# A change to a kernel

A Trainium2 kernel in Tile. Each change is traced through the code before it is run; then its result is given, and at the end why.

## The inputs

From the reference program:

~~~python
D_MODEL = 1024
BATCH = 1
SEQ = 1024
DEPTH = 2
GRID_W = 64
EPS = 1e-6
ROPE_THETA = 10000.0
Q_BLOCK = 128
MLA_HEADS = 6
MLA_NOPE = 64
MLA_ROPE = 32
MLA_V = 64
MLA_QK = MLA_NOPE + MLA_ROPE
Q_LORA = 256
KV_LORA = 128
MLA_WIDTH = MLA_HEADS * MLA_V
NA_HEADS = 6
NA_DIM = 64
NA_WIDTH = NA_HEADS * NA_DIM
NA_KR_MAX = 8
NA_KC = 16
DIFF_HEADS = 4
DIFF_QK = 32
DIFF_V = 2 * DIFF_QK
DIFF_WIDTH = DIFF_HEADS * DIFF_V
MIX_WIDTH = MLA_WIDTH + NA_WIDTH + DIFF_WIDTH
IN_SIZES = (Q_LORA, KV_LORA, MLA_ROPE, 3 * NA_WIDTH, 3 * DIFF_WIDTH, MLA_WIDTH, NA_WIDTH, DIFF_WIDTH)
N_IN = sum(IN_SIZES)
IN_SPLITS = tuple(sum(IN_SIZES[:i + 1]) for i in range(len(IN_SIZES) - 1))
kernel_name = "hybrid_mla_natten_diff_encoder"
_drawn_inputs = setup_inputs
def setup_inputs(seed: int = 0) -> dict:
    key = jax.random.key(seed)
    ks = jax.random.split(key, 24)
    f32 = jnp.float32
    L = DEPTH
    def nrm(k, shape, s):
        return jax.random.normal(k, shape, f32) * s
    def gain(k, shape):
        return 1.0 + 0.05 * jax.random.normal(k, shape, f32)
    return {
        "x": jax.random.normal(ks[0], (BATCH, SEQ, D_MODEL), f32),
        "c": jax.random.normal(ks[1], (BATCH, D_MODEL), f32),
        "ada_w": nrm(ks[2], (L, D_MODEL, 3 * D_MODEL), 0.5 * D_MODEL ** -0.5),
        "ada_b": nrm(ks[3], (L, 3 * D_MODEL), 0.02),
        "norm_g": gain(ks[4], (L, D_MODEL)),
        "w_in": nrm(ks[5], (L, D_MODEL, N_IN), D_MODEL ** -0.5),
        "q_lat_g": gain(ks[6], (L, Q_LORA)),
        "w_uq": nrm(ks[7], (L, Q_LORA, MLA_HEADS * MLA_QK), Q_LORA ** -0.5),
        "kv_lat_g": gain(ks[8], (L, KV_LORA)),
        "w_ukv": nrm(ks[9], (L, KV_LORA, MLA_HEADS * (MLA_NOPE + MLA_V)), KV_LORA ** -0.5),
        "mla_q_g": gain(ks[10], (L, MLA_QK)),
        "mla_k_g": gain(ks[11], (L, MLA_QK)),
        "na_q_g": gain(ks[12], (L, NA_DIM)),
        "na_k_g": gain(ks[13], (L, NA_DIM)),
        "na_rpb": nrm(ks[14], (L, NA_HEADS, 2 * NA_KR_MAX - 1, 2 * NA_KC - 1), 0.1),
        "diff_q_g": gain(ks[15], (L, DIFF_QK)),
        "diff_k_g": gain(ks[16], (L, DIFF_QK)),
        "lam_q1": nrm(ks[17], (L, DIFF_QK), 0.1),
        "lam_k1": nrm(ks[18], (L, DIFF_QK), 0.1),
        "lam_q2": nrm(ks[19], (L, DIFF_QK), 0.1),
        "lam_k2": nrm(ks[20], (L, DIFF_QK), 0.1),
        "subln_g": gain(ks[21], (L, DIFF_V)),
        "w_out": nrm(ks[22], (L, MIX_WIDTH, D_MODEL), MIX_WIDTH ** -0.5),
    }
def setup_inputs(seed=0):
    import zlib
    import numpy as np
    out = dict(_drawn_inputs(seed))
    spreads = {}
    factors = {'ada_b': 4.734,
     'norm_g': 7.898,
     'q_lat_g': 8.0,
     'w_uq': 4.107,
     'kv_lat_g': 8.0,
     'mla_q_g': 8.0,
     'mla_k_g': 8.0,
     'na_q_g': 8.0,
     'na_k_g': 8.0,
     'na_rpb': 8.0,
     'diff_q_g': 8.0,
     'diff_k_g': 8.0,
     'lam_q1': 8.0,
     'lam_k1': 8.0,
     'lam_q2': 8.0,
     'lam_k2': 8.0,
     'subln_g': 8.0}
    for name, (base, spread) in spreads.items():
        noise = np.random.default_rng([zlib.crc32(name.encode()), seed]).standard_normal(out[name].shape)
        drawn = base * np.exp(spread * noise) if base else spread * noise
        out[name] = __import__('jax').numpy.asarray(drawn.astype(out[name].dtype))
    for name, factor in factors.items():
        out[name] = (out[name] * factor).astype(out[name].dtype)
    return out
~~~

## The kernel

This version passes the check below. Parts that the changes do not touch are left out, as marked.

~~~python
import math
from contextlib import ExitStack
import numpy as np
import concourse.bass as bass
import concourse.tile as tile
from concourse import mybir
from concourse.masks import make_identity
from concourse._compat import with_exitstack
F32 = mybir.dt.float32
F32R = mybir.dt.float32r
AF = mybir.ActivationFunctionType
ALU = mybir.AluOpType
AX = mybir.AxisListType
S = 1024
D = 1024
NT = 8
EPS = 1e-6
NEG = -1.0e30
N_IN = 3360
C_LAT, C_NA, C_DIFF, C_GATE = 0, 416, 1568, 2336
MLA_H, NA_H, DIFF_H = 6, 6, 4
HOOK_LEAD = 4
NA_CHUNKS = [(0, 4), (0, 4), (0, 5), (1, 5), (2, 5), (3, 5), (4, 4), (4, 4)]
# ... lines 24 to 55 left out
):
    nc = tc.nc
    V, A, G, PE = nc.vector, nc.scalar, nc.gpsimd, nc.tensor
    taps = taps or {}
    A.preload_act_table_set("natural_log_exp_and_others")
    cp = ctx.enter_context(tc.tile_pool(name="cp", bufs=1))
    bp = ctx.enter_context(tc.tile_pool(name="bp", bufs=1))
    ps_s = ctx.enter_context(tc.tile_pool(name="ps_s", bufs=2, space=bass.MemoryType.PSUM))
    ps_1 = ctx.enter_context(tc.tile_pool(name="ps_1", bufs=2, space=bass.MemoryType.PSUM))
    dp = ctx.enter_context(tc.tile_pool(name="dp", bufs=1, space=bass.MemoryType.DRAM))
    xmid = dp.tile([S, D], F32, name="xmid")
    rpb_rep = dp.tile([depth * NA_H, 15, 64, 127], F32, name="rpb_rep")
    count = [0]
    def T(pool, tag, shape, dt=F32, bufs=1):
        count[0] += 1
        return pool.tile(shape, dt, tag=tag, name=f"{tag}_{count[0]}", bufs=bufs)
    class Ring:
        def __init__(self, views):
            self.views, self.i = views, 0
        def __call__(self):
            self.i += 1
            return self.views[(self.i - 1) % len(self.views)]
    def pbig(dt=F32):
        return T(bp, "Pb", [128, 4096], dt)
    def cut(t, *spans):
        return Ring([t[:, a:b] for a, b in spans])
    def rawtile(shape, dt=F32):
        return T(bp, "raw", shape, dt, bufs=2)
    def psS():
        return T(ps_s, "S", [128, 1024], F32, bufs=2)
    def psT():
        return T(ps_1, "T", [128, 512], F32, bufs=3)
    def psO():
        return T(ps_1, "O", [128, 512], F32, bufs=1)
    def f(ap):
        return ap.bitcast(F32)
    def tap(name, ap):
        if name in taps:
            nc.sync.dma_start(taps[name], ap)
    def copy_act(o, i, scale=1.0):
        A.activation(o, i, AF.Copy, scale=scale)
    ident = T(cp, "ident", [128, 128])
# ... lines 98 to 111 left out
    csb = T(cp, "csb", [128, 8])
    nc.sync.dma_start(csb, c.rearrange("o (p k) -> (o p) k", k=8))
    ssb = T(cp, "ssb", [128, 8])
    A.activation(ssb, csb, AF.Exp, scale=-1.0)
    V.tensor_scalar(ssb, ssb, 1.0, 3.0e38, ALU.add, ALU.min)
    V.reciprocal(ssb, ssb)
    V.tensor_mul(ssb, ssb, csb)
    x0 = [T(bp, t, [128, 3, 1024]) for t in ("n1q", "n1k", "n1v")]
    x0 = [x0[i // 3][:, i % 3] for i in range(8)]
    R = T(bp, "R", [128, 16384], F32R)
    hT = R.rearrange("p (th k l n) -> p th k l n", th=2, k=8, l=2)
    forms = R[:, 0:8192].rearrange("p (s n) -> p s n", s=8)
    PT = R[:, 8192:16384].rearrange("p (l k n) -> p l k n", l=2, k=8)
    pb0 = pbig()
    ring0 = cut(pb0, (0, 1024), (1024, 2048), (2048, 3072), (3072, 4096))
    vT, mod = [], []
    for l in range(depth):
        vr = ring0()[0:40, 0:128]
        G.memset(vr, 0.0)
        rows = [
            (0, ada_b[l].rearrange("(a b) -> a b", b=128)),
            (24, norm_g[l].rearrange("(a b) -> a b", b=128)),
# ... lines 134 to 143 left out
        pv = psT()
# ... lines 145 to 156 left out
    def ada_block(l, j0, nb, raw, eng):
        n = nb * 128
        src = ada_w[l].rearrange("(p k) n -> p k n", k=8)[:, :, j0 * 128:j0 * 128 + n]
        nc.sync.dma_start(raw, src)
        acc = T(cp, "acc", [128, 128]) if nb == 1 else ring0()[:, 0:256]
        eng.tensor_scalar(acc[:, 0:n], raw[:, 0], ssb[:, 0:1], None, ALU.mult)
        for k in range(1, 8):
            eng.scalar_tensor_tensor(acc[:, 0:n], raw[:, k], ssb[:, k:k + 1], acc[:, 0:n], ALU.mult, ALU.add)
        pm = psT()
        for b in range(nb):
            PE.matmul(pm[:, b:b + 1], acc[:, b * 128:(b + 1) * 128], one, start=True, stop=True)
        V.tensor_tensor(mod[l][:, j0:j0 + nb], pm[:, 0:nb], vT[l][:, j0:j0 + nb], ALU.add)
    def ada_late(l, j):
        raw = T(cp, "t4", [128, 8, 128])
        ada_block(l, j, 1, raw, V)
    AT = [T(cp, f"AT{l}", [128, 8]) for l in range(depth)]
    def ada_scale(l):
        V.scalar_tensor_tensor(AT[l], mod[l][:, 8:16], 1.0, vT[l][:, 24:32], ALU.add, ALU.mult)
    def rstd_newton(dst, ss, n, width):
        w = T(cp, "t2", [128, 640])
        v, y, t = w[:, 0:width], w[:, 128:128 + width], w[:, 256:256 + width]
        V.tensor_scalar(v, ss, 1.0 / n, EPS, ALU.mult, ALU.add)
        A.activation(y, v, AF.Ln)
        A.activation(y, y, AF.Exp, scale=-0.5)
        V.tensor_tensor(t, y, y, ALU.mult)
        V.tensor_tensor(t, t, v, ALU.mult)
        V.tensor_scalar(t, t, -0.5, 1.5, ALU.mult, ALU.add)
        V.tensor_tensor(dst, y, t, ALU.mult)
    def norm_tile(l, tt, xt, xr, hbuf):
        h = hbuf.rearrange("p (k n) -> p k n", k=8)
        st = T(cp, "st", [128, 8], bufs=2)
        A.activation(h, xt.rearrange("p (k n) -> p k n", k=8), AF.Square, accum_out=st[:, 0:1])
        V.tensor_scalar(st[:, 1:2], st[:, 0:1], 1.0 / D, EPS, ALU.mult, ALU.add)
        A.activation(st[:, 2:3], st[:, 1:2], AF.Ln)
        A.activation(st[:, 2:3], st[:, 2:3], AF.Exp, scale=-0.5)
        V.scalar_tensor_tensor(st[:, 3:4], st[:, 2:3], st[:, 1:2], st[:, 2:3], ALU.mult, ALU.mult)
        V.tensor_scalar(st[:, 3:4], st[:, 3:4], -0.5, 1.5, ALU.mult, ALU.add)
        V.tensor_tensor(st[:, 4:5], st[:, 2:3], st[:, 3:4], ALU.mult)
        V.tensor_scalar(xr, xt, st[:, 4:5], None, ALU.mult)
        ps = psS().rearrange("p (k n) -> p k n", k=8)
        for k in range(8):
            PE.transpose(ps[:, k], xr[:, k * 128:(k + 1) * 128], ident)
        for k in range(8):
            A.activation(h[:, k], ps[:, k], AF.Identity, bias=mod[l][:, k:k + 1], scale=AT[l][:, k:k + 1])
        th, tq = tt // 4, tt % 4
        hi = hT[:, th, :, 0, tq * 128:(tq + 1) * 128]
        lo = hT[:, th, :, 1, tq * 128:(tq + 1) * 128]
        V.tensor_copy(hi, h)
        V.tensor_tensor(lo, h, f(hi), ALU.subtract)
    for tt in range(8):
        nc.scalar.dma_start(x0[tt], x_t[tt])
    araw = T(bp, "n2", [128, 4, 8, 256])
    for i, j0 in enumerate((8, 10, 12, 14, 0, 2, 4, 6)):
        ada_block(0, j0, 2, araw[:, i % 4], V)
    ada_scale(0)
    for tt in range(8):
        norm_tile(0, tt, x0[tt], x0[tt], ring0())
    ropet = T(cp, "rope", [128, 8, 32])
    nc.sync.dma_start(ropet, rope)
    cmask = T(cp, "cmask", [128, 64])
    nc.sync.dma_start(cmask, colmask)
    late = [(0, j) for j in range(16, 24)] + [(1, j) for j in range(24) if depth > 1]
    def late_step():
        if late:
            ada_late(*late.pop(0))
    for l in range(depth):
        lam_init = 0.8 - 0.6 * math.exp(-0.3 * l)
        if l > 0:
            while late:
                late_step()
        Wsg = T(bp, "sg", [128, 8, 1024], F32R)
        Wpb = pbig(F32R).rearrange("p (s n) -> p s n", s=4)
        piece = Ring([Wsg[:, i] for i in range(8)] + [Wpb[:, i] for i in range(4)])
        gpiece = Ring([Wpb[:, i] for i in range(4)])
        def load_chunk(c0, n):
            pieces = []
            for kp in range(4):
                raw = rawtile([128, 2, 512])
                src = w_in[l, kp * 256:(kp + 1) * 256, c0:c0 + n].rearrange("(k p) n -> p k n", p=128)
                nc.sync.dma_start(raw[:, :, 0:n], src)
                for kk in range(2):
                    p = piece()
                    V.tensor_copy(p[:, 0:n], raw[:, kk, 0:n])
                    G.tensor_tensor(p[:, 512:512 + n], raw[:, kk, 0:n], f(p[:, 0:n]), ALU.subtract)
                    pieces.append(p)
            return pieces
        def proj_chunk(c0, n, evict):
            pieces = load_chunk(c0, n)
            for tt in range(8):
                th, tq = tt // 4, tt % 4
                ps = psT()[:, 0:n]
                for k in range(8):
                    hi = hT[:, th, k, 0, tq * 128:(tq + 1) * 128]
                    lo = hT[:, th, k, 1, tq * 128:(tq + 1) * 128]
                    PE.matmul(ps, hi, pieces[k][:, 0:n], start=(k == 0), stop=False)
                    PE.matmul(ps, hi, pieces[k][:, 512:512 + n], start=False, stop=False)
                    PE.matmul(ps, lo, pieces[k][:, 0:n], start=False, stop=(k == 7))
                evict(tt, ps)
                late_step()
        def sumsq(ps, n, dsts):
            sq = T(cp, "t2", [128, 640])
            A.activation(sq[:, 0:n], ps, AF.Square)
            for lo_, hi_, w, dst in dsts:
                V.tensor_reduce(dst, sq[:, lo_:hi_].rearrange("p (g w) -> p g w", w=w), AX.X, ALU.add)
        n2 = T(bp, "n2", [128, 8, 1184])
        st_lat = T(cp, "st_lat", [128, 3, 8])
        def ev_lat(tt, ps):
            V.tensor_copy(n2[:, tt, 0:416], ps)
            sumsq(ps, 416, [(0, 256, 256, st_lat[:, 0, tt:tt + 1]),
                            (256, 384, 128, st_lat[:, 1, tt:tt + 1]),
                            (384, 416, 32, st_lat[:, 2, tt:tt + 1])])
# ... lines 268 to 272 left out
        def ev_dqk(tt, ps):
            V.tensor_copy(n2[:, tt, 416:928], ps)
            sumsq(ps, 512, [(0, 512, 32, st_d[:, tt])])
        proj_chunk(C_DIFF, 512, ev_dqk)
        rs_d = T(cp, "rs_d", [128, 8, 16])
        rstd_newton(rs_d.rearrange("p a b -> p (a b)"), st_d.rearrange("p a b -> p (a b)"), 32, 128)
        def rope_table(dst, gain, scale):
            cosb, sinb = ropet[:, :, 0:16], ropet[:, :, 16:32]
            for i, (tb, col, s) in enumerate(((cosb, 0, scale), (cosb, 16, scale), (sinb, 0, scale), (sinb, 16, -scale))):
                gcol = gain[:, col:col + 16].unsqueeze(1).to_broadcast([128, 8, 16])
                V.scalar_tensor_tensor(dst[:, :, i * 16:(i + 1) * 16], tb, s, gcol, ALU.mult, ALU.mult)
        def rope_apply(eng, dst, src, tb, tmp, shape):
            m = shape
            cb = tb[:, :, 0:32].unsqueeze(2).to_broadcast([128, 8, m, 32])
            sb = tb[:, :, 32:64].unsqueeze(2).to_broadcast([128, 8, m, 32])
            t1, t2 = tmp
            eng.tensor_tensor(t1, src, cb, ALU.mult)
            eng.tensor_tensor(t2, src, sb, ALU.mult)
            eng.tensor_tensor(dst[..., 0:16], t1[..., 0:16], t2[..., 16:32], ALU.add)
            eng.tensor_tensor(dst[..., 16:32], t1[..., 16:32], t2[..., 0:16], ALU.add)
        sc = T(bp, "n1v", [128, 3, 1024])
        dtab = [sc[:, 0, i * 512:(i + 1) * 512].rearrange("p (t n) -> p t n", t=8) for i in range(2)]
        grow = T(cp, "grow", [128, 2, 32])
# ... lines 296 to 306 left out
        def ev_dv(tt, ps):
            copy_act(n2[:, tt, 928:1184], ps)
        proj_chunk(C_DIFF + 512, 256, ev_dv)
        nq = T(bp, "n1q", [128, 8, 384])
        nk = T(bp, "n1k", [128, 8, 384])
        nv = T(bp, "n1v", [128, 8, 384])
        st_n = T(cp, "st_n", [128, 8, 12])
        rs_n = T(cp, "rs_n", [128, 8, 12])
        def ev_nq(tt, ps):
            V.tensor_copy(nq[:, tt], ps)
            sumsq(ps, 384, [(0, 384, 64, st_n[:, tt, 0:6])])
        def ev_nk(tt, ps):
            V.tensor_copy(nk[:, tt], ps)
            sumsq(ps, 384, [(0, 384, 64, st_n[:, tt, 6:12])])
        def ev_nv(tt, ps):
            copy_act(nv[:, tt], ps)
# ... lines 323 to 329 left out
        for i in range(6):
            src = (nq, nk)[i // 3][:, :, (i % 3) * 128:(i % 3 + 1) * 128].rearrange("p t (h d) -> p t h d", h=2)
            G.tensor_tensor(src, src, rs_n[:, :, 2 * i:2 * i + 2].unsqueeze(3).to_broadcast([128, 8, 2, 64]), ALU.mult)
        sg = T(bp, "sg", [128, 8, 1024])
        for j in range(8):
            raw = rawtile([128, 8, 128])
            c0 = C_GATE + j * 128
            nc.sync.dma_start(raw, w_in[l, :, c0:c0 + 128].rearrange("(k p) n -> p k n", p=128))
            wg = []
            for half in range(2):
                w = gpiece().rearrange("p (l k n) -> p l k n", l=2, k=4)
                V.tensor_copy(w[:, 0], raw[:, half * 4:half * 4 + 4])
                G.tensor_tensor(w[:, 1], raw[:, half * 4:half * 4 + 4], f(w[:, 0]), ALU.subtract)
                wg.append(w)
            for th in range(2):
                ps = psT()
                for k in range(8):
                    w = wg[k // 4]
                    PE.matmul(ps, w[:, 0, k % 4], hT[:, th, k, 0], start=(k == 0), stop=False)
                    PE.matmul(ps, w[:, 0, k % 4], hT[:, th, k, 1], start=False, stop=False)
                    PE.matmul(ps, w[:, 1, k % 4], hT[:, th, k, 0], start=False, stop=(k == 7))
                g = sg[:, j, th * 512:(th + 1) * 512]
                A.activation(g, ps, AF.Exp, scale=-1.0)
                V.tensor_scalar(g, g, 1.0, 1.0e18, ALU.add, ALU.min)
                A.activation(g, g, AF.Ln)
                A.activation(g, g, AF.Exp, scale=-1.0)
                if j >= 6:
                    V.scalar_tensor_tensor(g, ps, vT[l][:, 42:43], g, ALU.mult, ALU.mult)
                else:
                    V.tensor_tensor(g, ps, g, ALU.mult)
                late_step()
        tap(f"n2_{l}", n2)
        tap(f"sg_{l}", sg)
        pb = pbig()
        att_na_p = cut(pb, *((640 * i, 640 * i + 640) for i in range(6)))
        att_p = cut(pb, (0, 1024), (1024, 2048), (2048, 3072))
        att_m_u = cut(pb, (3072, 3584))
        def transpose_split(src_cols, hi4, lo4, n):
            pt = psT()
            for i in range(n):
                PE.transpose(pt[:, i * 128:(i + 1) * 128], src_cols(i), ident)
            pv = pt[:, 0:n * 128].rearrange("p (k n) -> p k n", n=128)
            copy_act(hi4, pv)
            V.tensor_tensor(lo4, pv, f(hi4), ALU.subtract)
        def v_split(dst, src, odd):
            a, b = (64, 0) if odd else (0, 64)
            G.tensor_scalar(dst[:, :, a:a + 64], src, 1.0, 0.0, ALU.mult, ALU.add)
            G.tensor_tensor(dst[:, :, b:b + 64], src, f(dst[:, :, a:a + 64]), ALU.subtract)
        def join(O, u, odd):
            m, o = (64, 0) if odd else (0, 64)
            if len(u.shape) == 3:
                O = O.rearrange("p (a b) -> p a b", b=64)
            copy_act(u[m:m + 64], O[o:o + 64])
            V.tensor_tensor(u[m:m + 64], O[m:m + 64], u[m:m + 64], ALU.add)
        def gate_mul(u, j, qb, odd):
            m = 64 if odd else 0
            g = sg[m:m + 64, j, qb * 512:(qb + 1) * 512]
            if len(u.shape) == 3:
                g = g.rearrange("p (a b) -> p a b", b=64)
            G.tensor_tensor(g, g, u[m:m + 64], ALU.mult)
# ... lines 390 to 407 left out
        def na_forms(h):
# ... lines 409 to 412 left out
            q, khi, klo = (forms[:, 4 * e + i] for i in range(3))
            ps_ = slice((h // 2) * 128, (h // 2 + 1) * 128)
            for th in range(2):
                ns = slice(th * 512, (th + 1) * 512)
                ps = psT()
                for t in range(4):
                    PE.transpose(ps[:, t * 128:(t + 1) * 128], nq[:, th * 4 + t, ps_], ident)
                A.activation(q[m:m + 64, ns], ps[m:m + 64], AF.Copy, scale=gq)
                V.scalar_tensor_tensor(q[o:o + 64, ns], ps[m:m + 64], gq, f(q[m:m + 64, ns]), ALU.mult, ALU.subtract)
            kn = rawtile([128, 8, 2, 64]) if e else T(cp, "t4", [128, 8, 2, 64])
            V.tensor_copy(kn, nk[:, :, hs].unsqueeze(2).to_broadcast([128, 8, 2, 64]))
            for th in range(2):
                ns = slice(th * 512, (th + 1) * 512)
                ps = psT()
                for t in range(4):
                    PE.transpose(ps[:, t * 128:(t + 1) * 128], kn[:, th * 4 + t].rearrange("p h d -> p (h d)"), ident)
                copy_act(khi[:, ns], ps)
                V.tensor_tensor(klo[:, ns], ps, f(khi[:, ns]), ALU.subtract)
            v_split(forms[:, 4 * e + 3].rearrange("p (t d) -> p t d", t=8), nv[:, :, hs], e)
        def na_item(h, p):
            e, qb, tq = h % 2, p // 4, p % 4
            c0, n = NA_CHUNKS[p]
            w = n * 64
            q, khi, klo = (forms[:, 4 * e + i] for i in range(3))
            box = {}
            def first():
                te, tm = na_tabs[h]
                ps = psS().rearrange("p (a b) -> p a b", a=2)
                for a in range(2):
                    ks = slice(c0 * 128 + a * w, c0 * 128 + (a + 1) * w)
                    PE.matmul(ps[:, a, 0:w], q[:, p * 128:(p + 1) * 128], khi[:, ks], start=True, stop=False)
                    PE.matmul(ps[:, a, 0:w], q[:, p * 128:(p + 1) * 128], klo[:, ks], start=False, stop=True)
                b0 = 2 * c0 - 2 * p + 7
                tb = tm[:, b0 - 3:b0 - 3 + 2 * n] if 2 <= p <= 5 else te[:, b0 - 1:b0 - 1 + 2 * n]
                pb = att_na_p()[:, 0:640]
                stt = T(cp, "sm", [128, 8], bufs=8)
                V.tensor_tensor_reduce(pb[:, 0:2 * w].rearrange("p (a b) -> p a b", a=2), ps[:, :, 0:w],
                                       tb.rearrange("p b c -> p (b c)").rearrange("p (a b) -> p a b", a=2),
                                       -1.0, 3.0e38, ALU.add, ALU.min, stt[:, 0:1])
                A.activation(pb[:, 0:2 * w], pb[:, 0:2 * w], AF.Exp, bias=stt[:, 0:1], scale=-1.0,
                             accum_out=stt[:, 1:2])
                V.reciprocal(stt[:, 2:3], stt[:, 1:2])
                G.tensor_scalar(pb[:, 0:2 * w], pb[:, 0:2 * w], stt[:, 2:3], 0.0, ALU.mult, ALU.add)
                box["p"] = pb
            def second():
                pb = box["p"]
                main = 0 if qb == 0 else 4
                qs = slice(tq * 128, (tq + 1) * 128)
                inside = [cc for cc in range(c0, c0 + n) if main <= cc < main + 4]
                rest = [cc for cc in range(c0, c0 + n) if cc not in inside]
                s_rest = 4 + rest[0] - (4 if qb == 0 else 2) if rest else 0
                for grp, s0 in ((inside, inside[0] - main), (rest, s_rest)):
                    if grp:
                        m = len(grp)
                        transpose_split(lambda i: pb[:, (grp[0] - c0 + i) * 128:(grp[0] - c0 + i + 1) * 128],
                                        PT[:, 0, s0:s0 + m, qs], PT[:, 1, s0:s0 + m, qs], m)
            def third():
                vst = forms[:, 4 * e + 3].rearrange("p (t d) -> p t d", t=8)
                O = psO()
                if qb == 0:
                    order = [(1, 1, 0, 4), (2, 2, 0, 4), (3, 3, 0, 4), (0, 0, 0, 3), (4, 4, 2, 4), (5, 5, 3, 4)]
                else:
                    order = [(4, 0, 0, 4), (5, 1, 0, 4), (6, 2, 0, 4), (7, 3, 1, 4), (3, 5, 0, 2), (2, 4, 0, 1)]
                for i, (cc, s, t0, t1) in enumerate(order):
                    for hl in range(2):
                        PE.matmul(O[:, t0 * 128:t1 * 128], vst[:, cc], PT[:, hl, s, t0 * 128:t1 * 128],
                                  start=(i == 0 and hl == 0), stop=(i == 5 and hl == 1), skip_group_check=True)
                u = nk[:, :, h * 64:(h + 1) * 64]
                join(O, u, e)
                gate_mul(u, 3 + h // 2, qb, e)
            return first, second, (third if tq == 3 else None)
        def pv_block(vst, qb):
            O = psO()
            for k in range(8):
                for hl in range(2):
                    PE.matmul(O, vst[:, k], PT[:, hl, k], start=(k == 0 and hl == 0), stop=(k == 7 and hl == 1))
            return O
        def to_pt(pb, tq):
            qs = slice(tq * 128, (tq + 1) * 128)
            for kh in range(2):
                transpose_split(lambda i: pb[:, (kh * 4 + i) * 128:(kh * 4 + i + 1) * 128],
                                PT[:, 0, kh * 4:kh * 4 + 4, qs], PT[:, 1, kh * 4:kh * 4 + 4, qs], 4)
        def diff_setup():
            st = T(bp, "n1q", [128, 3, 1024], F32R)
            sc = T(bp, "n1v", [128, 3072])
            lrow = sc[:, 2048:2176].rearrange("p (a b) -> p a b", a=4)
            for i, src in enumerate((lam_q1, lam_k1, lam_q2, lam_k2)):
                nc.sync.dma_start(lrow[:, i], src[l:l + 1].partition_broadcast(128))
            lam = T(cp, "lam", [128, 4])
            for i in range(2):
                V.tensor_tensor(lrow[:, 2 * i], lrow[:, 2 * i], lrow[:, 2 * i + 1], ALU.mult)
                V.tensor_reduce(lam[:, i:i + 1], lrow[:, 2 * i], AX.X, ALU.add)
            A.activation(lam[:, 0:2], lam[:, 0:2], AF.Exp)
            V.tensor_tensor(lam[:, 2:3], lam[:, 1:2], lam[:, 0:1], ALU.subtract)
            V.tensor_scalar(lam[:, 2:3], lam[:, 2:3], -lam_init, None, ALU.add)
            lsq = sc[:, 512:1024].rearrange("p (a b n) -> p a b n", a=2, b=4)
            return {"lsq": [lsq[:, i] for i in range(2)], "st": Ring([st[:, i] for i in range(3)]), "u": cut(sc, (0, 512)),
                    "w": cut(sc, (1024, 1536), (1536, 2048)), "p1": Ring([sc[:, 2048:3072], pb[:, 3072:4096]]), "nlam": lam[:, 2:3]}
        def diff_forms(h, env):
            e = h % 2
            for side in range(2):
                c0 = 416 + side * 256 + h * 64
                src = n2[:, :, c0:c0 + 64].rearrange("p t (m d) -> p t m d", m=2)
                for m in range(2):
                    st = env["st"]().rearrange("p (t a b d) -> p t a b d", t=8, a=2, b=2)
                    s1 = src[:, :, m].unsqueeze(2).to_broadcast([128, 8, 2, 32])
                    hi = st[:, :, 0] if side == 0 else st[:, :, :, 0]
                    lo = st[:, :, 1] if side == 0 else st[:, :, :, 1]
                    V.tensor_copy(hi, s1)
                    G.tensor_tensor(lo, s1, f(hi), ALU.subtract)
                    for th in range(2):
                        ps = psT()
                        for t in range(4):
                            PE.transpose(ps.bitcast(F32R)[:, t * 128:(t + 1) * 128],
                                         st[:, th * 4 + t].rearrange("p a b d -> p (a b d)"), identr)
                        copy_act(forms[:, 4 * e + 2 * side + m, th * 512:(th + 1) * 512], ps)
        def diff_v(h):
            v = rawtile([128, 8, 128], F32R)
            v_split(v, n2[:, :, 928 + h * 64:928 + (h + 1) * 64], h % 2)
            return v
        def diff_item(h, qt):
            e, qb, tq = h % 2, qt // 4, qt % 4
            box = {}
            def first():
                nlam = envs["diff"]["nlam"]
                lsq = envs["diff"]["lsq"][(2 * h + qb) % 2]
                pbs = []
                stt = T(cp, "sm", [128, 8], bufs=8)
                for m in range(2):
                    q, k = forms[:, 4 * e + m], forms[:, 4 * e + 2 + m]
                    ps = psS()
                    for a in range(2):
                        PE.matmul(ps[:, a * 512:(a + 1) * 512], q[:, qt * 128:(qt + 1) * 128],
                                  k[:, a * 512:(a + 1) * 512], start=True, stop=True)
                    V.tensor_reduce(stt[:, m:m + 1], ps, AX.X, ALU.max, negate=True)
                    pb = envs["diff"]["p1"]() if m else att_p()
                    A.activation(pb, ps, AF.Exp, bias=stt[:, m:m + 1], accum_out=stt[:, 2 + m:3 + m])
                    pbs.append(pb)
                V.reciprocal(stt[:, 4:5], stt[:, 3:4])
                V.scalar_tensor_tensor(stt[:, 5:6], stt[:, 2:3], nlam, stt[:, 4:5], ALU.mult, ALU.mult)
                G.tensor_scalar(lsq[:, tq], eps64.to_broadcast([128, 64]), stt[:, 2:3], stt[:, 2:3], ALU.mult, ALU.mult)
                V.scalar_tensor_tensor(pbs[0], pbs[1], stt[:, 5:6], pbs[0], ALU.mult, ALU.add)
                box["p"] = pbs[0]
            def second():
                to_pt(box["p"], tq)
            def third():
                lsq = envs["diff"]["lsq"][(2 * h + qb) % 2]
                O = pv_block(vsts["diff", h], qb)
                u = envs["diff"]["u"]()
                join(O, u, e)
                r = slice(64, 128) if e else slice(0, 64)
                y = envs["diff"]["w"]()[r]
                A.activation(y, u[r], AF.Square)
                pss = psT()
                PE.matmul(pss[r], blk[r, r], y, start=True, stop=False, skip_group_check=True)
                for i in range(4):
                    PE.matmul(pss[r, i * 128:(i + 1) * 128], lsq[:, i], ident, start=False, stop=(i == 3), skip_group_check=True)
                A.activation(y, pss[r], AF.Ln, scale=1.0 / 64)
                A.activation(y, y, AF.Exp, scale=-0.5)
                G.tensor_tensor(u[r], u[r], y, ALU.mult)
                gate_mul(u, 6 + h // 2, qb, e)
            return first, second, (third if tq == 3 else None)
        def mla_latents():
            la = T(bp, "n1q", [128, 3, 1024], F32R)
            lb = T(bp, "n1k", [128, 3, 1024], F32R)
            latT = ((la[:, 0], la[:, 1]), (lb[:, 0], lb[:, 1]), (la[:, 2], lb[:, 2]))
            for i, (a, b) in enumerate(((0, 256), (256, 384))):
                src = n2[:, :, a:b]
                G.tensor_tensor(src, src, rs_lat[:, i].unsqueeze(2).to_broadcast([128, 8, b - a]), ALU.mult)
            for kc in range(3):
                for th in range(2):
                    pt = psT()
                    for t in range(4):
                        PE.transpose(pt[:, t * 128:(t + 1) * 128], n2[:, th * 4 + t, kc * 128:(kc + 1) * 128], ident)
                    hi, lo = (latT[kc][i][:, th * 512:(th + 1) * 512] for i in range(2))
                    copy_act(hi, pt)
                    V.tensor_tensor(lo, pt, f(hi), ALU.subtract)
            grow = T(cp, "grow", [128, 2, 32])
            for i, src in enumerate((mla_q_g, mla_k_g)):
                nc.sync.dma_start(grow[:, i], src[l:l + 1, 64:96].partition_broadcast(128))
            tabs = T(cp, "t4", [128, 2, 8, 64])
            rope_table(tabs[:, 0], grow[:, 0], 1.0)
            rope_table(tabs[:, 1], grow[:, 1], 1.0)
            kper = T(cp, "kper", [128, 8, 32])
            w = T(cp, "t2", [128, 640])[:, 0:512].rearrange("p (a t m d) -> p a t m d", a=2, t=8, m=1)
            rope_apply(G, kper.unsqueeze(2), n2[:, :, 384:416].unsqueeze(2), tabs[:, 1], (w[:, 0], w[:, 1]), 1)
            return latT, tabs, kper
        def mla_weights():
            wq = R[:, 0:2304].rearrange("p (k l n) -> p k l n", k=2, l=2)
            wk = R[:, 2304:3072].rearrange("p (l h n) -> p l h n", l=2, h=6)
            kv = w_ukv[l].rearrange("p (h a n) -> p h a n", h=6, a=2)
            parts = [(w_uq[l, kc * 128:(kc + 1) * 128], wq[:, kc, 0], wq[:, kc, 1], 32 + kc) for kc in range(2)]
            parts.append((kv[:, :, 0], wk[:, 0], wk[:, 1], 34))
            for src, hi, lo, gc in parts:
                split_gained(src, hi, lo, gc, T(cp, "t2", [128, 640]))
            return wq, wk
        def split_gained(src, hi, lo, gc, raw):
            if len(src.shape) == 3:
                raw = raw[:, 0:384].rearrange("p (h n) -> p h n", h=6)
            else:
                raw = raw[:, 0:576]
            nc.sync.dma_start(raw, src)
            gcol = vT[l][:, gc:gc + 1]
            V.tensor_scalar(hi, raw, gcol, None, ALU.mult)
            V.scalar_tensor_tensor(lo, raw, gcol, f(hi), ALU.mult, ALU.subtract)
        def mla_up(latT, wq, wk):
            nm = T(bp, "n2", [128, 8, 1184])
            st_q = T(cp, "st_q", [128, 8, 6])
            st_k = T(cp, "st_k", [128, 8, 6])
# ... lines 622 to 651 left out
        def mla_up_v(latT, wv):
            nmv = T(bp, "n1v", [128, 8, 384])
            w0, w1 = (wv[:, i].rearrange("p h n -> p (h n)") for i in range(2))
            for tt in range(8):
                ts_ = slice(tt * 128, (tt + 1) * 128)
                hi, lo = (latT[2][i][:, ts_] for i in range(2))
                ps = psT()[:, 0:384]
                PE.matmul(ps, hi, w0, start=True, stop=False)
                PE.matmul(ps, hi, w1, start=False, stop=False)
                PE.matmul(ps, lo, w0, start=False, stop=True)
                copy_act(nmv[:, tt], ps)
            return nmv
        def mla_v(h, nmv):
            v = rawtile([128, 8, 128], F32R)
            v_split(v, nmv[:, :, h * 64:(h + 1) * 64], h % 2)
            return v
# ... lines 668 to 692 left out
        def mla_item(h, qt):
# ... lines 694 to 711 left out
            def second():
                to_pt(box["p"], tq)
            def third():
                O = pv_block(vsts["mla", h], qb)
                u = att_m_u()
                join(O, u, e)
                gate_mul(u, h // 2, qb, e)
            return first, second, (third if tq == 3 else None)
        wo = {}
        def load_wo(k, hi, lo, n, raw):
            for c0 in range(0, 1024, n):
                nc.sync.dma_start(raw[:, 0:n], w_out[l, k * 128:(k + 1) * 128, c0:c0 + n])
                V.tensor_copy(hi[:, c0:c0 + n], raw[:, 0:n])
                G.tensor_tensor(lo[:, c0:c0 + n], raw[:, 0:n], f(hi[:, c0:c0 + n]), ALU.subtract)
            wo[k] = (hi, lo)
        def load_wo_early():
            a, b = T(bp, "n1q", [128, 3, 1024], F32R), T(bp, "n1k", [128, 3, 1024], F32R)
            for k, (hi, lo) in enumerate(((a[:, 0], a[:, 1]), (b[:, 0], b[:, 1]), (a[:, 2], b[:, 2]))):
                load_wo(k, hi, lo, 512, pb[:, 3584:4096])
        def load_wo_late():
            a, b = T(bp, "n2", [128, 8, 1024], F32R), T(bp, "n1v", [128, 2, 1024], F32R)
            for i in range(5):
                hi, lo = (a[:, 2 * i], a[:, 2 * i + 1]) if i < 4 else (b[:, 0], b[:, 1])
                if i % 2:
                    load_wo(3 + i, hi, lo, 512, pb[:, 3584:4096])
                else:
                    load_wo(3 + i, hi, lo, 1024, T(cp, "t4", [128, 1024]))
        na_tabs, vsts, envs = {}, {}, {}
        def h_na(h):
            def run():
                na_forms(h)
                na_tabs[h] = na_table(h)
            return run
        def h_diff(h):
            def run():
                if h == 0:
                    envs["diff"] = diff_setup()
                diff_forms(h, envs["diff"])
                vsts["diff", h] = diff_v(h)
                if h == DIFF_H - 1:
                    envs["lat"] = mla_latents()
            return run
        def h_mla(h):
            def run():
                if h == 0:
                    latT, tabs, kper = envs["lat"]
                    envs["mla"] = (mla_up(latT, *mla_weights()), tabs, kper)
                mla_forms(h, envs["mla"])
                if h:
                    vsts["mla", h] = mla_v(h, envs["nmv"])
                if h == 3:
                    load_wo_early()
                if h == 5:
                    load_wo_late()
            return run
        def h_mla_v():
            envs["nmv"] = mla_up_v(envs["lat"][0], envs["mla"][0][1])
            vsts["mla", 0] = mla_v(0, envs["nmv"])
# ... lines 770 to 781 left out
        for i, (first, second, third, ahead) in enumerate(items):
# ... lines 783 to 788 left out
            if third:
                third()
        tap(f"mix_{l}", sg)
        gb = T(cp, "t4", [128, 1024])
        ring1 = cut(pbig(), (0, 1024), (1024, 2048), (2048, 3072), (3072, 4096))
        onest = ring1()
        G.memset(onest[:, 0:128], 1.0)
        psg = psS()
        for j in range(8):
            dg = onest[:, 128 + (j % 4) * 128:256 + (j % 4) * 128]
            G.tensor_scalar(dg, ident, mod[l][:, 16 + j:17 + j], 0.0, ALU.mult, ALU.add)
            PE.matmul(psg[:, j * 128:(j + 1) * 128], onest[:, 0:128], dg, start=True, stop=True)
        copy_act(gb, psg)
        if l + 1 < depth:
            ada_scale(l + 1)
        for tt in range(8):
            xt = ring1()
            nc.sync.dma_start(xt, x_t[tt] if l == 0 else xm_t[tt])
            ps = psS()
            for half in range(2):
                mx = rawtile([128, 2, 4, 128], F32R)
                src = sg[:, half * 4:half * 4 + 4, tt * 128:(tt + 1) * 128]
                V.tensor_copy(mx[:, 0], src)
                G.tensor_tensor(mx[:, 1], src, f(mx[:, 0]), ALU.subtract)
                for k in range(4):
                    w = wo[half * 4 + k]
                    first, last = half == 0 and k == 0, half == 1 and k == 3
                    for n in range(2):
                        o, ns = ps[:, n * 512:(n + 1) * 512], slice(n * 512, (n + 1) * 512)
                        PE.matmul(o, mx[:, 0, k], w[0][:, ns], start=first, stop=False)
                        PE.matmul(o, mx[:, 0, k], w[1][:, ns], start=False, stop=False)
                        PE.matmul(o, mx[:, 1, k], w[0][:, ns], start=False, stop=last)
            yt = ring1()
            V.tensor_tensor(yt, ps, gb, ALU.mult)
# ... lines 823 to 828 left out
_INS = ["x", "c", "ada_w", "ada_b", "norm_g", "w_in", "q_lat_g", "w_uq", "kv_lat_g", "w_ukv", "mla_q_g", "mla_k_g",
        "na_q_g", "na_k_g", "na_rpb", "diff_q_g", "diff_k_g", "lam_q1", "lam_k1", "lam_q2", "lam_k2", "subln_g",
        "w_out"]
def constants():
    inv = np.float32(10000.0) ** (-np.arange(0, 32, 2, dtype=np.float32) / np.float32(32))
    ang = np.arange(S, dtype=np.float32)[:, None] * inv.astype(np.float32)[None, :]
    t = np.concatenate([np.cos(ang), np.sin(ang)], axis=1).astype(np.float32)
    rope = np.ascontiguousarray(t.reshape(8, 128, 32).transpose(1, 0, 2))
    cq, ck = np.arange(64)[:, None], np.arange(64)[None, :]
    start = np.clip(cq - 8, 0, 48)
    m = np.where((ck >= start) & (ck < start + 16), 0.0, NEG).astype(np.float32)
    return rope, np.ascontiguousarray(np.concatenate([m, m], axis=0))
def host_arrays(inputs):
    arrays = {}
    for name in _INS:
        a = np.asarray(inputs[name])
        if name == "x":
            a = a[0]
        if name == "na_rpb":
            a = np.pad(a, ((0, 0), (0, 0), (0, 0), (48, 48)))
        arrays[name] = np.ascontiguousarray(a)
    arrays["rope_t"], arrays["colmask"] = constants()
    return arrays
def kernel(**inputs):
# ... lines 853 to 856 left out
    for name, a in host_arrays(inputs).items():
        arrays[f"in_{name}_dram"] = a
        args.append(nc.dram_tensor(f"in_{name}_dram", a.shape, F32, kind="ExternalInput").ap())
    args.append(nc.dram_tensor("out_0_dram", (S, D), F32, kind="ExternalOutput").ap())
# ... lines 861 to 865 left out
~~~

## The check

Each version is built for the chip and then run in the instruction-level simulator with its race detector on. The run must end, and the outputs must be finite and agree with the reference within bounds. A version can fail by a data race, a semaphore race, a deadlock, NaN or inf, wrong values, a read of memory that it has not written, or a refusal by the build. The simulator fills memory that was never written with NaN and refuses most reads of bytes that still belong to an earlier tile. Tile gives a tile its slot at its first write; tiles of one tag take their slots in the order in which the code first writes them, while other ready work may be reordered; a deadlock over slots is found when the kernel is built.

## Change 1, to the kernel above

~~~diff
--- before.py
+++ after.py
@@ -118,10 +118,10 @@
     V.tensor_mul(ssb, ssb, csb)
     x0 = [T(bp, t, [128, 3, 1024]) for t in ("n1q", "n1k", "n1v")]
     x0 = [x0[i // 3][:, i % 3] for i in range(8)]
-    R = T(bp, "R", [128, 16384], F32R)
-    hT = R.rearrange("p (th k l n) -> p th k l n", th=2, k=8, l=2)
-    forms = R[:, 0:8192].rearrange("p (s n) -> p s n", s=8)
-    PT = R[:, 8192:16384].rearrange("p (l k n) -> p l k n", l=2, k=8)
+    hT = [None, None]
+    def new_hT():
+        for th in range(2):
+            hT[th] = T(bp, f"R{th}", [128, 8192], F32R).rearrange("p (k l n) -> p k l n", k=8, l=2)
     pb0 = pbig()
     ring0 = cut(pb0, (0, 1024), (1024, 2048), (2048, 3072), (3072, 4096))
     vT, mod = [], []
@@ -199,8 +199,8 @@
         for k in range(8):
             A.activation(h[:, k], ps[:, k], AF.Identity, bias=mod[l][:, k:k + 1], scale=AT[l][:, k:k + 1])
         th, tq = tt // 4, tt % 4
-        hi = hT[:, th, :, 0, tq * 128:(tq + 1) * 128]
-        lo = hT[:, th, :, 1, tq * 128:(tq + 1) * 128]
+        hi = hT[th][:, :, 0, tq * 128:(tq + 1) * 128]
+        lo = hT[th][:, :, 1, tq * 128:(tq + 1) * 128]
         V.tensor_copy(hi, h)
         V.tensor_tensor(lo, h, f(hi), ALU.subtract)
     for tt in range(8):
@@ -209,6 +209,7 @@
     for i, j0 in enumerate((8, 10, 12, 14, 0, 2, 4, 6)):
         ada_block(0, j0, 2, araw[:, i % 4], V)
     ada_scale(0)
+    new_hT()
     for tt in range(8):
         norm_tile(0, tt, x0[tt], x0[tt], ring0())
     ropet = T(cp, "rope", [128, 8, 32])
@@ -246,8 +247,8 @@
                 th, tq = tt // 4, tt % 4
                 ps = psT()[:, 0:n]
                 for k in range(8):
-                    hi = hT[:, th, k, 0, tq * 128:(tq + 1) * 128]
-                    lo = hT[:, th, k, 1, tq * 128:(tq + 1) * 128]
+                    hi = hT[th][:, k, 0, tq * 128:(tq + 1) * 128]
+                    lo = hT[th][:, k, 1, tq * 128:(tq + 1) * 128]
                     PE.matmul(ps, hi, pieces[k][:, 0:n], start=(k == 0), stop=False)
                     PE.matmul(ps, hi, pieces[k][:, 512:512 + n], start=False, stop=False)
                     PE.matmul(ps, lo, pieces[k][:, 0:n], start=False, stop=(k == 7))
@@ -345,9 +346,9 @@
                 ps = psT()
                 for k in range(8):
                     w = wg[k // 4]
-                    PE.matmul(ps, w[:, 0, k % 4], hT[:, th, k, 0], start=(k == 0), stop=False)
-                    PE.matmul(ps, w[:, 0, k % 4], hT[:, th, k, 1], start=False, stop=False)
-                    PE.matmul(ps, w[:, 1, k % 4], hT[:, th, k, 0], start=False, stop=(k == 7))
+                    PE.matmul(ps, w[:, 0, k % 4], hT[th][:, k, 0], start=(k == 0), stop=False)
+                    PE.matmul(ps, w[:, 0, k % 4], hT[th][:, k, 1], start=False, stop=False)
+                    PE.matmul(ps, w[:, 1, k % 4], hT[th][:, k, 0], start=False, stop=(k == 7))
                 g = sg[:, j, th * 512:(th + 1) * 512]
                 A.activation(g, ps, AF.Exp, scale=-1.0)
                 V.tensor_scalar(g, g, 1.0, 1.0e18, ALU.add, ALU.min)
@@ -364,6 +365,19 @@
         att_na_p = cut(pb, *((640 * i, 640 * i + 640) for i in range(6)))
         att_p = cut(pb, (0, 1024), (1024, 2048), (2048, 3072))
         att_m_u = cut(pb, (3072, 3584))
+        forms_t = T(bp, "R0", [128, 8192], F32R)
+        forms = forms_t.rearrange("p (s n) -> p s n", s=8)
+        PTf = T(bp, "R1", [128, 2, 8, 512])
+        PTr = []
+        def transpose_plain(src_cols, dst, n, act):
+            pt = psT()
+            for i in range(n):
+                PE.transpose(pt[:, i * 128:(i + 1) * 128], src_cols(i), ident)
+            pv = pt[:, 0:n * 128].rearrange("p (k n) -> p k n", n=128)
+            if act:
+                copy_act(dst, pv)
+            else:
+                V.tensor_copy(dst, pv)
         def transpose_split(src_cols, hi4, lo4, n):
             pt = psT()
             for i in range(n):
@@ -428,7 +442,6 @@
                     PE.transpose(ps[:, t * 128:(t + 1) * 128], kn[:, th * 4 + t].rearrange("p h d -> p (h d)"), ident)
                 copy_act(khi[:, ns], ps)
                 V.tensor_tensor(klo[:, ns], ps, f(khi[:, ns]), ALU.subtract)
-            v_split(forms[:, 4 * e + 3].rearrange("p (t d) -> p t d", t=8), nv[:, :, hs], e)
         def na_item(h, p):
             e, qb, tq = h % 2, p // 4, p % 4
             c0, n = NA_CHUNKS[p]
@@ -464,30 +477,31 @@
                 for grp, s0 in ((inside, inside[0] - main), (rest, s_rest)):
                     if grp:
                         m = len(grp)
-                        transpose_split(lambda i: pb[:, (grp[0] - c0 + i) * 128:(grp[0] - c0 + i + 1) * 128],
-                                        PT[:, 0, s0:s0 + m, qs], PT[:, 1, s0:s0 + m, qs], m)
+                        transpose_plain(lambda i: pb[:, (grp[0] - c0 + i) * 128:(grp[0] - c0 + i + 1) * 128],
+                                        PTf[:, qb, s0:s0 + m, qs], m, True)
             def third():
-                vst = forms[:, 4 * e + 3].rearrange("p (t d) -> p t d", t=8)
+                m = 64 * e
                 O = psO()
                 if qb == 0:
                     order = [(1, 1, 0, 4), (2, 2, 0, 4), (3, 3, 0, 4), (0, 0, 0, 3), (4, 4, 2, 4), (5, 5, 3, 4)]
                 else:
                     order = [(4, 0, 0, 4), (5, 1, 0, 4), (6, 2, 0, 4), (7, 3, 1, 4), (3, 5, 0, 2), (2, 4, 0, 1)]
                 for i, (cc, s, t0, t1) in enumerate(order):
-                    for hl in range(2):
-                        PE.matmul(O[:, t0 * 128:t1 * 128], vst[:, cc], PT[:, hl, s, t0 * 128:t1 * 128],
-                                  start=(i == 0 and hl == 0), stop=(i == 5 and hl == 1), skip_group_check=True)
-                u = nk[:, :, h * 64:(h + 1) * 64]
-                join(O, u, e)
-                gate_mul(u, 3 + h // 2, qb, e)
+                    PE.matmul(O[m:m + 64, t0 * 128:t1 * 128], nv[:, cc, h * 64:(h + 1) * 64],
+                              PTf[:, qb, s, t0 * 128:t1 * 128], start=(i == 0), stop=(i == 5), skip_group_check=True)
+                g = sg[m:m + 64, 3 + h // 2, qb * 512:(qb + 1) * 512]
+                V.tensor_tensor(g, g, O[m:m + 64], ALU.mult)
             return first, second, (third if tq == 3 else None)
         def pv_block(vst, qb):
             O = psO()
             for k in range(8):
                 for hl in range(2):
-                    PE.matmul(O, vst[:, k], PT[:, hl, k], start=(k == 0 and hl == 0), stop=(k == 7 and hl == 1))
+                    PE.matmul(O, vst[:, k], PTr[0][:, hl, k], start=(k == 0 and hl == 0), stop=(k == 7 and hl == 1))
             return O
         def to_pt(pb, tq):
+            if not PTr:
+                PTr.append(T(bp, "R1", [128, 2, 8, 512], F32R))
+            PT = PTr[0]
             qs = slice(tq * 128, (tq + 1) * 128)
             for kh in range(2):
                 transpose_split(lambda i: pb[:, (kh * 4 + i) * 128:(kh * 4 + i + 1) * 128],
@@ -526,10 +540,6 @@
                             PE.transpose(ps.bitcast(F32R)[:, t * 128:(t + 1) * 128],
                                          st[:, th * 4 + t].rearrange("p a b d -> p (a b d)"), identr)
                         copy_act(forms[:, 4 * e + 2 * side + m, th * 512:(th + 1) * 512], ps)
-        def diff_v(h):
-            v = rawtile([128, 8, 128], F32R)
-            v_split(v, n2[:, :, 928 + h * 64:928 + (h + 1) * 64], h % 2)
-            return v
         def diff_item(h, qt):
             e, qb, tq = h % 2, qt // 4, qt % 4
             box = {}
@@ -554,23 +564,27 @@
                 V.scalar_tensor_tensor(pbs[0], pbs[1], stt[:, 5:6], pbs[0], ALU.mult, ALU.add)
                 box["p"] = pbs[0]
             def second():
-                to_pt(box["p"], tq)
+                qs = slice(tq * 128, (tq + 1) * 128)
+                for kh in range(2):
+                    transpose_plain(lambda i: box["p"][:, (kh * 4 + i) * 128:(kh * 4 + i + 1) * 128],
+                                    PTf[:, qb, kh * 4:kh * 4 + 4, qs], 4, True)
             def third():
                 lsq = envs["diff"]["lsq"][(2 * h + qb) % 2]
-                O = pv_block(vsts["diff", h], qb)
-                u = envs["diff"]["u"]()
-                join(O, u, e)
                 r = slice(64, 128) if e else slice(0, 64)
+                O = psO()
+                for k in range(8):
+                    PE.matmul(O[r], n2[:, k, 928 + h * 64:928 + (h + 1) * 64], PTf[:, qb, k], start=(k == 0), stop=(k == 7))
                 y = envs["diff"]["w"]()[r]
-                A.activation(y, u[r], AF.Square)
+                A.activation(y, O[r], AF.Square)
                 pss = psT()
                 PE.matmul(pss[r], blk[r, r], y, start=True, stop=False, skip_group_check=True)
                 for i in range(4):
                     PE.matmul(pss[r, i * 128:(i + 1) * 128], lsq[:, i], ident, start=False, stop=(i == 3), skip_group_check=True)
                 A.activation(y, pss[r], AF.Ln, scale=1.0 / 64)
                 A.activation(y, y, AF.Exp, scale=-0.5)
-                G.tensor_tensor(u[r], u[r], y, ALU.mult)
-                gate_mul(u, 6 + h // 2, qb, e)
+                g = sg[r, 6 + h // 2, qb * 512:(qb + 1) * 512]
+                G.tensor_tensor(g, g, y, ALU.mult)
+                V.tensor_tensor(g, g, O[r], ALU.mult)
             return first, second, (third if tq == 3 else None)
         def mla_latents():
             la = T(bp, "n1q", [128, 3, 1024], F32R)
@@ -598,8 +612,8 @@
             rope_apply(G, kper.unsqueeze(2), n2[:, :, 384:416].unsqueeze(2), tabs[:, 1], (w[:, 0], w[:, 1]), 1)
             return latT, tabs, kper
         def mla_weights():
-            wq = R[:, 0:2304].rearrange("p (k l n) -> p k l n", k=2, l=2)
-            wk = R[:, 2304:3072].rearrange("p (l h n) -> p l h n", l=2, h=6)
+            wq = forms_t[:, 0:2304].rearrange("p (k l n) -> p k l n", k=2, l=2)
+            wk = forms_t[:, 2304:3072].rearrange("p (l h n) -> p l h n", l=2, h=6)
             kv = w_ukv[l].rearrange("p (h a n) -> p h a n", h=6, a=2)
             parts = [(w_uq[l, kc * 128:(kc + 1) * 128], wq[:, kc, 0], wq[:, kc, 1], 32 + kc) for kc in range(2)]
             parts.append((kv[:, :, 0], wk[:, 0], wk[:, 1], 34))
@@ -747,7 +761,6 @@
                 if h == 0:
                     envs["diff"] = diff_setup()
                 diff_forms(h, envs["diff"])
-                vsts["diff", h] = diff_v(h)
                 if h == DIFF_H - 1:
                     envs["lat"] = mla_latents()
             return run
@@ -801,6 +814,7 @@
         copy_act(gb, psg)
         if l + 1 < depth:
             ada_scale(l + 1)
+            new_hT()
         for tt in range(8):
             xt = ring1()
             nc.sync.dma_start(xt, x_t[tt] if l == 0 else xm_t[tt])
~~~

### Trace

1. The hunks in order.
 - The 16384-wide tile `R` becomes a pair of tiles, tags `R0` and `R1`, 8192 fp32r words each, made by `new_hT()`. `norm_tile`, `proj_chunk` and the gate block index `hT[th]`.
 - `new_hT()` is called before the layer-0 norms and again at the end of a layer.
 - After the gates, `forms_t` takes tag `R0` and `PTf` ([128,2,8,512] fp32) takes tag `R1`. `transpose_plain` is added, with `psT`.
 - `na_forms` loses its `v_split` of `nv`.
 - `na_item.second` writes `PTf[:, qb, ...]`. `third` multiplies `nv[:, cc, ...]` by `PTf` into `O[m:m+64]`, and V multiplies the gate in.
 - `pv_block` and `to_pt` use a later `R1` tile, `PTr[0]`.
 - `diff_v` is removed. `diff_item.third` reads `n2[:, k, 928 + h * 64:...]` directly.
 - `mla_weights` slices `forms_t`, and the hook `h_diff` drops its `diff_v` call.

2. Space: 8192 words are 32768 bytes, and two such tiles equal the old 65536 bytes. `PTf` is 2·8·512 = 8192 words and `PTr` is the same, so every later tile of tags `R0` and `R1` fits its slot. There is no growth.

3. Are `hT` writes under the right names? For tt=0, th=0 and columns 0:128 of `R0` are written; for tt=3, columns 384:512; tt=4 starts `R1`; tt=7 ends it. `proj_chunk` reads `hT[th][:, k, 0, ...]` with the same k, l and tq. `new_hT()` at layer end precedes the next layer's norms, the printed `norm_tile(0, ...)` calls being the layer-0 ones. The names agree.

4. Is the `R0`/`R1` succession circular? `forms_t` and `PTf` are first written after the gate matmuls, which are the last printed readers of `hT`. `PTr` is first written by an MLA `second`, and `PTf` is last read in `diff_item(3, 7).third`. The end of the loop body (`if third: third()`) puts each third after its item, so an MLA `second` comes later if the left-out loop lines keep item order. `new_hT()` follows all of the attention. This order is acyclic.

5. Are the new matmuls legal? For h odd, m=64: lhsT is `nv[:, cc, h*64:(h+1)*64]`, K=128 and M=64. Output is partitions 64..127, 512 fp32 columns, one bank. Both operands are fp32 in SBUF. For NA qb=0 the first matmul spans columns 0:512 with `start=True` and the later ones accumulate; the Trainium skill's PSUM page has the first flag clear the bits over the bank and written quadrants and then set them on the columns that this matmul writes, here all 512, so the later partial-column matmuls add. The sixth, (5,5,3,4), stops. V's product reads one PSUM operand and one SBUF operand, and the G product in diff reads only SBUF. All legal.

6. Is any `PTf` element unwritten when read? For p=0, chunks 0..3 fill s=0..3 at columns 0:128. For p=2, (0,5) gives inside 0..3 and rest [4], s_rest=4+4-4=4, columns 256:384. For p=3, (1,5) gives rest [4,5] at s=4,5, columns 384:512. The order reads s=0 over t 0..3, s=4 over t 2..4 and s=5 over t 3..4. For qb=1, p=4 (2,5): rest [2,3], s_rest=4+2-2=4, which covers s=4 and s=5 at t=0; p=5 (3,5): rest [3], s_rest=5 at t=1. The reads (3,5,0,2) and (2,4,0,1) match. Diff writes all eight s for four tq. Coverage holds.

7. Does moving the `nv` read clash with tag `n1v`? Formerly `nv` was last read by `na_forms(5)`; now by `na_item(5, 7).third`. `diff_setup` makes `sc` with tag `n1v` in the hook of diff head 0, and `HOOK_LEAD = 4` says hooks run ahead of their item. The first write to `sc`, the `lrow` DMA, must then wait for that third. What does that chain hold? `lrow`, `lam`, and in diff `first` one `psS` tile whose exp goes to `sc[:, 2048:3072]`. `diff_forms(0)` writes `st` (tag `n1q`, last read as `nq` by `na_forms(5)`) and forms 0..3, while NA head 5 uses 4..7; it does not touch `sc`. Its `psT` tiles therefore drain, and the NA seconds get theirs. The NA firsts have their `psS` tiles earlier in code. The wait is long, but no cycle is shown here.

8. The same question for `n2`. Formerly the V columns of `n2` were copied by `diff_v(3)` inside the hook, so after `h_diff(3)`, with `mla_latents` at its end, the tile was finished with. Now `n2[:, k, 928 + h * 64:...]` is read by `diff_item(3, 3).third` and `diff_item(3, 7).third`. The tile cannot be released before the last diff item.

9. Who wants that slot? `mla_up` begins `nm = T(bp, "n2", [128, 8, 1184])`, tag `n2`, bufs=1. It is called in `h_mla(0)`, the hook of the first MLA head, with lead 4. A lead of four before `mla_item(0, 0)` lands near `diff_item(3, 4)`, ahead of the seconds of the last diff items and of `diff_item(3, 7).third`. The loop and hook placement are left out. The split of `h_mla_v`, whose `nmv` takes the `n1v` slot still held by the diff `sc`, fits `h_mla(0)` running while diff items remain.

10. Can other work pass that blocked write? `mla_up` projects eight token tiles through PSUM and evicts them into `nm`; its body is left out, but `mla_up_v` beside it takes `psT()` per tt. Suppose tag `T`, bufs=3: tt=0,1,2 fill the three slots, their evictions into `nm` wait for the release of `n2`, and tt=3 waits for a slot. Tiles of one tag are first written in code order, so `psT` of the remaining diff seconds, via `transpose_plain`, queues behind tt=3..7. Without those transposes `PTf[:, 1]` is incomplete, and `diff_item(3, 7).third`, which reads `n2` and also needs its own `pss = psT()`, cannot run. The ring closes: `nm` waits on the third, the third on a `psT` slot, the slot on an eviction into `nm`. With `psS` instead (2 slots), any remaining diff firsts would be stuck likewise.

11. Does reordering of ready work open the ring? No: the diff transposes are not ready without a slot, and the slot order is fixed by the code.

12. Are there other consequences? `sg` gets each gate product once, `O` stays live until the last V read, and `psO` has one buffer with serial use. Nothing there precedes the ring.

13. Weighing: the arithmetic, coverage and space close. The lengthened life of `n2` against the ahead-of-time `nm` yields a slot cycle that holds on every schedule, provided the hook runs ahead as its constant says. The forecast is a deadlock over slots, found when the kernel is built. The remaining doubt is the unprinted hook placement and body of `mla_up`.

Verdict before the run: it deadlocks (chance of passing: 17 in 100).

### Result

The version deadlocked.

~~~text
DeadlockException: Deadlock detected!
Tile Pb_1058_7650 (needed by I-7673, InstDMACopy from kernel.py::820) is waiting for a slot of tag 'Pb' of pool 'bp' (bufs=1); all of that tag's slots are held by Pb_292_3061.
Tile t4_1007_7277 (needed by I-7278, InstDMACopy from kernel.py::737) is waiting for a slot of tag 't4' of pool 'cp' (bufs=1); all of that tag's slots are held by t4_677_5191.
Tile grow_1633_12617 (needed by I-12618, InstDMACopy from kernel.py::606) is waiting for a slot of tag 'grow' of pool 'cp' (bufs=1); all of that tag's slots are held by grow_1153_8929.
Tile n2_727_5474 (needed by I-5491, InstTensorCopy from kernel.py::651) is waiting for a slot of tag 'n2' of pool 'bp' (bufs=1); all of that tag's slots are held by n2_51_494.
Tile T_740_5514 (needed by I-5515, InstMatmult from kernel.py::648) is waiting for a slot of tag 'T' of pool 'ps_1' (bufs=3); all of that tag's slots are held by T_734_5484, T_736_5495, T_738_5506.
If the tiles on a line above must be live at the same time, raise bufs= for their tag or give some of them another tag.
  line 875, in kernel: with tile.TileContext(nc) as tc:
~~~

## Trying a fix

Steps 8 to 10 found this. At 651 `n2_727` is `nm`, waiting on `n2_51`, whose V columns the diff thirds read; at 648 `T_740` is tt=3 behind `T_734`, `T_736`, `T_738`. A repair must end those reads inside `h_diff`; a plain fp32 copy keeps the unsplit product.

~~~diff
--- before.py
+++ after.py
@@ -541,4 +541,8 @@
                                          st[:, th * 4 + t].rearrange("p a b d -> p (a b d)"), identr)
                         copy_act(forms[:, 4 * e + 2 * side + m, th * 512:(th + 1) * 512], ps)
+        def diff_v(h):
+            v = rawtile([128, 8, 64])
+            V.tensor_copy(v, n2[:, :, 928 + h * 64:928 + (h + 1) * 64])
+            return v
         def diff_item(h, qt):
             e, qb, tq = h % 2, qt // 4, qt % 4
@@ -574,5 +578,5 @@
                 O = psO()
                 for k in range(8):
-                    PE.matmul(O[r], n2[:, k, 928 + h * 64:928 + (h + 1) * 64], PTf[:, qb, k], start=(k == 0), stop=(k == 7))
+                    PE.matmul(O[r], vsts["diff", h][:, k], PTf[:, qb, k], start=(k == 0), stop=(k == 7))
                 y = envs["diff"]["w"]()[r]
                 A.activation(y, O[r], AF.Square)
@@ -762,4 +766,5 @@
                     envs["diff"] = diff_setup()
                 diff_forms(h, envs["diff"])
+                vsts["diff", h] = diff_v(h)
                 if h == DIFF_H - 1:
                     envs["lat"] = mla_latents()
~~~

The last reads of `n2` are again in `h_diff(3)`, so `nm` can be written before the diff thirds. The copy is 8·64 = 512 words in a `raw` slot that already holds 1024, with the order and lifetime the passing kernel had there. The `n1v` successor of `nv` is not in the message. A hidden fault could lie in `O` now living past `pss`, or in `PTr` succeeding `PTf`; neither shows a cycle in printed lines. Chance of passing: 85 in 100.

The patched version passed the check.

The passing run confirms that ending the `n2` reads in `h_diff` cures the fault; the patched version was not run on a chip. "`T_740` is tt=3" guessed at `mla_up`'s left-out body: the query projection has 576 columns, a `psT` tile 512, so the token tile is unsettled. "A repair must end those reads inside `h_diff`" was too strict: the message itself names more slots or another tag as a way, which was not tried. The patch gives up the direct `n2` read for four copies, though likely only head 3 needs one; the loop that places the hooks is left out.

## Why change 1 failed

The deciding rule comes from the builder's stated slot order: a tag with one slot passes to its next tile only after the last reader of the earlier one, and ready work cannot overtake the first-write order within a tag. Before the change, `diff_v` protected these lines, since the hook copied the columns and each `third` read only the copy.

On a chip. The build stops while the instructions are being ordered, so no program exists and nothing reaches a chip.

The trace in hindsight. Steps 8 to 10 decided it. One detail of step 10 is unsettled: it counts one `T` tile per token tile, but the query projection has 576 columns and a `psT` tile has 512, so the three holders need not belong to tt=0, 1 and 2. The ring is the same. Step 9 inferred the hook placement from `HOOK_LEAD = 4` and `h_mla_v`, and step 10 assumed `psT` in `mla_up`; those lines are left out. The message settles that `T` is the blocked tag, so the `psS` alternative was not what stopped it. Step 7's `nv` chain is still in the patched version, which builds, so it closes no ring. Step 7 also gives NA head 5 the forms 4 to 7; with the `v_split` gone from `na_forms` it uses only 4 to 6, which does not alter the argument.

To carry over. When a change moves the last use of a tile to a later place, find the tile that takes its slot next and check whether the code first writes that tile before the new last use. Then check whether that use, or work that it waits for, needs slots, such as PSUM ones, that the blocked writer's own work holds or is ahead in line for.
